# A change to a kernel

A Trainium2 kernel in raw Bass. Each change is traced through the code before it is run; then its result is given, and at the end why.

## The inputs

From the reference program:

~~~python
D_MODEL = 1024
BATCH = 1
SEQ = 1024
DEPTH = 1
DEC_BATCH = 8
DEC_SEQ = 4
PAST_LEN = 2048
PAGE_SIZE = 128
D_MIX = D_MODEL
D_A = D_MIX // 2
D_B = D_MIX - D_A
H_A = 4
DV_A = D_A // H_A
DK_A = DV_A // 2
H_B = 4
DH_B = D_B // H_B
CONV_W = 4
CHUNK = 64
Q_BLOCK = 128
PLE_DIM = 256
EPS = 1e-6
D_IN = 4 * D_A + 3 * D_B
SPLITS = [D_A, 2 * D_A, 3 * D_A, 4 * D_A, 4 * D_A + D_B, 4 * D_A + 2 * D_B]
kernel_name = "hymba_diffattn_mlstm_step"
~~~

The reference program's inputs, by name, type and shape:

~~~text
x_prompt: float32 [1, 1024, 1024]
x_sample: float32 [8, 4, 1024]
cache_k: float32 [1, 160, 128, 4, 128]
cache_v: float32 [1, 160, 128, 4, 128]
state_conv: float32 [1, 8, 3, 512]
state_C: float32 [1, 8, 4, 128, 128]
state_n: float32 [1, 8, 4, 128]
state_m: float32 [1, 8, 4]
page_table: int32 [8, 16]
p_prompt: float32 [1, 1, 1024, 256]
p_sample: float32 [1, 8, 4, 256]
norm_pre_g: float32 [1, 1024]
norm_post_g: float32 [1, 1024]
w_in: float32 [1, 1024, 3584]
lam_q1: float32 [1, 64]
lam_k1: float32 [1, 64]
lam_q2: float32 [1, 64]
lam_k2: float32 [1, 64]
attn_norm_g: float32 [1, 512]
conv_w: float32 [1, 4, 512]
conv_b: float32 [1, 512]
w_q_b: float32 [1, 4, 128, 128]
w_k_b: float32 [1, 4, 128, 128]
w_v_b: float32 [1, 4, 128, 128]
w_if: float32 [1, 1536, 8]
b_if: float32 [1, 8]
mlstm_norm_g: float32 [1, 512]
mlstm_skip: float32 [1, 512]
w_out: float32 [1, 1024, 1024]
ple_w: float32 [1, 256, 1024]
ple_gate_w: float32 [1, 1024, 1024]
ple_norm_g: float32 [1, 1024]
~~~

## The kernel

This version passes the check below. Parts that the changes do not touch are left out, as marked.

~~~python
import concourse.bass as bass
from concourse import mybir
from contextlib import ExitStack
F32 = mybir.dt.float32
F32R = mybir.dt.float32r
I32 = mybir.dt.int32
BF16 = mybir.dt.bfloat16
ALU = mybir.AluOpType
ACT = mybir.ActivationFunctionType
AX = mybir.AxisListType
P = 128
D = 1024
H = 4
DH = 128
SEQ = 1024
NSEQ, STEPS = 8, 4
SMP = NSEQ * STEPS
TOK = SEQ + SMP
KC = D // P
NT = 28
CH = SEQ // P
# ... lines 22 to 27 left out
PLE = 256
EPS = 1e-6
# ... lines 30 to 32 left out
KSCALE = DH ** -0.5
QSCALE = 64 ** -0.5
PARAMS = 11
QA, KA, VA, ZA, XB, OB, ZB = (4 * n for n in range(7))
HALF = SEQ // 2
FIRST = HALF + SMP
# ... lines 39 to 44 left out
XT = [(t * P, P) for t in range(CH)] + [(SEQ, SMP)]
HEAD = [0, 1, 2, 3, 8, 4, 5, 6, 7]
# ... lines 47 to 57 left out
TILES = [7, 6, 5, 4, 3, 2, 1, 0]
# ... lines 59 to 62 left out
BATCHES, PACK = 2, 4
# ... lines 64 to 83 left out
    before, now = PARTS[u - 1] if 1 <= u <= UNITS else 0, PARTS[u] if u < UNITS else 0
# ... lines 85 to 92 left out
for pos in range(POSITIONS):
# ... lines 94 to 100 left out
    elif n < len(COST):
        n = KEY_STEPS + (len(COST) - KEY_STEPS) * (pos - first + 1) // (VALUES_END - first + 1)
    elif n < STEPS_OF_DECODE and pos % 2:
        n += 1
    DECODED.append(n)
assert DECODED[-1] == STEPS_OF_DECODE
VALUES_BEFORE = [sum(VALUE_STEP[m] < DECODED[CH + PHASES * u] for m in range(KEY_STEPS)) for u in range(UNITS)]
KORDER = [0, 1, 2, 3, 4, 6, 7, 5]
def at(u, phase):
    return CH + PHASES * u + phase
# ... lines 111 to 117 stand in the diff
    return 0 if i in (4, 6) else 7
def back_bank(i):
    return 1 if 4 <= i < CH - 1 else 6
def back_unit(i):
# ... lines 122 to 132 left out
def program(nc, io):
    ctx = ExitStack()
    with ctx:
# ... lines 136 to 139 left out
        ps = ctx.enter_context(nc.psum_tensor("ps", [P, 8, 512], F32))
        ident = sb("ident", [P, P])
# ... lines 142 to 144 left out
        place_pack = sb("place_pack", [P, BATCHES, P])
        mask_pack = sb("mask_pack", [P, 48])
        small = sb("small", [P, 160])
        sumsq, rstd, mhalf = small[:, 0:9], small[:, 16:25], small[:, 32:33]
# ... lines 149 to 168 left out
        def tok(tile, t0, n, rows=slice(0, P)):
            if t0 >= SEQ:
                return U0[rows, tile, HALF + t0 - SEQ:HALF + t0 - SEQ + n]
            return U0[rows, tile, t0:t0 + n] if t0 < HALF else U1[rows, tile, t0 - HALF:t0 - HALF + n]
        u1_end = (nc.sbuf_base + 31) // 32 * 32
        u1_base = u1_end - NT * HALF * 4
        u0_base = u1_base - NT * FIRST * 4
        top = [u1_end]
        def place(name, shape, dt=F32, offset=None):
            size = 2 if dt == BF16 else 4
            for n in shape[1:]:
                size *= n
            size = (size + 31) // 32 * 32
            if offset is None:
                offset = top[0]
                top[0] += size
            return nc.alloc_sbuf_tensor_at(name, shape, dt, offset=offset)
        Caug = place("Caug", [P, H, DH + 1])
        GT = place("GT", [P, P])
        base = top[0]
# ... lines 189 to 249 left out
        on = place("on", [P, 2, 512])
# ... lines 251 to 253 left out
        S = [None, place("S1", [P, PAST + SMP])]
# ... lines 255 to 263 left out
        weights_in = top[0]
        Kr = place("Kr", [P, GROUPS, 512])
        S[0] = place("S0", [P, PAST + SMP])
        kTs = place("kTs", [P, 2, H, GP * PAGE])
        assert top[0] <= base + 2 * KC * (FIRST + HALF) * 4, top[0]
        top[0] = base + 2 * KC * (FIRST + HALF) * 4
        rest_of_tail = top[0]
        Vr = place("Vr", [P, GROUPS, 512])
        q8 = place("q8", [P, NSEQ, H, 32])
        assert top[0] <= nc.sbuf_usable_end, top[0]
        top[0] = u0_base + XB * FIRST * 4
        vtok = place("vtok", [P, CH, 512])
        AO = place("AO", [P, BATCHES, DH])
        assert top[0] <= u0_base + ZB * FIRST * 4
        pp = place("pp", [P, 2, 2, SEQ], offset=u1_base + XB * HALF * 4)
        ktok = place("ktok", [P, CH, 512], offset=u1_base + XB * HALF * 4)
# ... lines 280 to 287 stand in the diff
        prow = place("prow", [P, PLE])
        pTt = place("pTt", [P, 2, P])
        plew = place("plew", [P, 2, D])
        assert top[0] <= nc.sbuf_usable_end, top[0]
        r0 = place("r0", [P, NT, FIRST], F32R, offset=u0_base)
        r1 = place("r1", [P, NT, HALF], F32R, offset=u1_base)
        def rtok(tile, t0, n):
            if t0 >= SEQ:
                return r0[:, tile, HALF + t0 - SEQ:HALF + t0 - SEQ + n]
            return r0[:, tile, t0:t0 + n] if t0 < HALF else r1[:, tile, t0 - HALF:t0 - HALF + n]
        rows = [place(f"rows{n}", [P, D], offset=u0_base + VA * FIRST * 4 + n * D * 4) for n in range(2)]
# ... lines 299 to 308 left out
        wgate_k = [wgate[k // half_k][:, k % half_k, :] for k in range(KC)]
        wgate_lo_k = [wgate_lo[k // half_k][:, k % half_k, :] for k in range(KC)]
        names = """masks_ready gpre_in sumsq_ready rstd_ready h_ready hT_ready hhi_ready hlo_ready whi_ready wlo_ready
# ... lines 312 to 319 left out
            row_min pexp w_done wT_ready wT_stored pv_ready psq prs on_ready onT_ready a_done wgate_in
            y_ready y_x prow_T prow_stored pw_ready x1T_ready gate_ready gate_sig t_done out_ready
            params_in out_sample out_state mean_ready w_step soft_step hist_in row_sq row_rs
# ... lines 323 to 333 stand in the diff
            for n, name in enumerate(steps.split()):
                signal[name], done[name] = (steps_done, 1), (steps_done, n + 1)
        x_in = [sem("x_in0"), sem("x_in1")]
# ... lines 337 to 342 left out
        row_in = [sem(f"row_in{n}") for n in range(3)]
        row_out = [sem(f"row_out{n}") for n in range(3)]
        pr_in = sem("pr_in")
# ... lines 346 to 356 left out
        def _(sp):
            def put(name, out, in_, **more):
                sp.dma_start(out, in_, **more).then_inc(s[name], 16)
            sp.dma_start(gpre, io["norm_pre_g"][0:1, :].broadcast_to([P, D])).then_inc(s["gpre_in"], 16)
            xs = io["x_sample"].rearrange("b t d -> (b t) d")
            def load_x(o):
                t0, n = XT[HEAD[o]]
                src = io["x_prompt"][0, t0:t0 + n, :] if HEAD[o] < CH else xs
                if o >= 2:
                    sp.wait_ge(s["h_ready"], o - 1)
                sp.dma_start(xrow[0:n, o % 2, :], src).then_inc(x_in[o % 2], 16)
# ... lines 368 to 383 left out
            for n, name in enumerate(("lam_q1", "lam_k1", "lam_q2", "lam_k2")):
                sp.dma_start(lamv[:, 64 * n:64 * n + 64], io[name][0:1, :].broadcast_to([P, 64])).then_inc(s["params_in"], 16)
# ... lines 386 to 396 left out
            sp.wait_ge(*done["lam_ready"])
# ... lines 398 to 408 left out
            sp.wait_ge(*done["s_nout"])
# ... lines 410 to 414 left out
            sp.wait_ge(*done["wg_stored"])
# ... lines 416 to 453 left out
            for pos in range(POSITIONS):
# ... lines 455 to 465 left out
                if turn_at == 0:
                    sp.wait_ge(*done["krow_stored"])
                    put("out_sample", io["k_sample"][0].rearrange("b t h d -> (b t) (h d)"), kS[:, :])
                if turn_at == 1:
                    sp.wait_ge(*done["vrow_stored"])
                    put("out_sample", io["v_sample"][0].rearrange("b t h d -> (b t) (h d)"), vS[:, :])
                if turn_at == 2:
                    sp.wait_ge(*done["last3_stored"])
                    put("out_sample", io["conv_prompt"][0, 0], xbP[:, :])
                if 3 <= turn_at < 3 + NSEQ:
                    b = turn_at - 3
                    sp.wait_ge(*done["xbrow_stored"])
                    put("out_sample", io["conv_sample"][0, b], xbS[STEPS * b + 1:STEPS * b + STEPS, :])
                if turn_at == 12:
                    sp.wait_ge(*done["state_stored"])
# ... lines 481 to 484 left out
                if turn_at == 14:
                    put("out_state", io["m_prompt"][0, 0].rearrange("(h o) -> h o", o=1), mcol[:, CH:CH + 1])
# ... lines 487 to 491 left out
                    sp.wait_ge(s["v_used"], VALUES_BEFORE[u])
                    sp.dma_start(wout[:, 2 * n:2 * n + 2, :], out_w[:, 2 * n:2 * n + 2, :]).then_inc(wout_in[n], 16)
            sp.wait_ge(s["vt_ready"], CH)
# ... lines 495 to 514 stand in the diff
            sp.wait_ge(*done["as_done"])
            gate_w = io["ple_gate_w"][0].rearrange("(k p) n -> p k n", p=P)
            for n in range(2):
# ... lines 518 to 532 stand in the diff
            sp.wait_ge(s["out_state"], 48)
            for n in range(2):
# ... lines 535 to 541 stand in the diff
            nc.gpsimd.memset(ones[:, :], 1.0).then_inc(s["zero_ready"], 1)
            nc.gpsimd.memset(mhalf, -0.5).then_inc(s["zero_ready"], 1)
            nc.gpsimd.memset(eps, EPS).then_inc(s["zero_ready"], 1)
            pool.wait_ge(s["zero_ready"], 4)
            nc.gpsimd.affine_select(out=ident[:, :], in_=ident[:, :], compare_op=ALU.not_equal, fill=1.0, base=0,
                                    pattern=[[-1, P]], channel_multiplier=1).then_inc(*signal["ident_ready"])
            def root(mean, out, wait, count, done):
                rows, cols = out.shape
                pool.wait_ge(*wait)
                nc.gpsimd.tensor_tensor(out, mean, eps[0:rows, :].broadcast_to([rows, cols]), ALU.add
                                        ).then_inc(s["mean_ready"], 1)
                pool.wait_ge(s["mean_ready"], count)
                nc.gpsimd.tensor_tensor(out, out, mhalf[0:rows, :].broadcast_to([rows, cols]), ALU.pow
                                        ).then_inc(*(s[done], 1) if done in s else signal[done])
# ... lines 556 to 559 left out
            nc.gpsimd.memset(place_pack[:, :, :], 0.0).then_inc(s["zero_ready"], 1)
# ... lines 561 to 563 left out
            nc.gpsimd.iota(iot[:, 0:1], pattern=[[0, 1]], base=0, channel_multiplier=1).then_inc(s["iota_ready"], 1)
            nc.gpsimd.iota(iot[:, 4:8], pattern=[[1, STEPS]], base=1, channel_multiplier=0).then_inc(s["iota_ready"], 1)
            nc.gpsimd.iota(iot[:, 8:12], pattern=[[8, PACK]], base=0, channel_multiplier=0).then_inc(s["iota_ready"], 1)
# ... lines 567 to 569 left out
            def own_columns(b, m):
                own = place_pack[:, b, :].rearrange("p (h s) -> p h s", h=H)[:, :, 16 * b:16 * b + 16]
                own = own.rearrange("p h (j t) -> p h j t", j=PACK)
# ... lines 573 to 582 left out
            nc.gpsimd.affine_select(out=seqmask, in_=seqmask, compare_op=ALU.is_ge, fill=0.0,
                                    base=STEPS - 1, pattern=[[STEPS, NSEQ]], channel_multiplier=-1
# ... lines 585 to 589 left out
            nc.gpsimd.affine_select(out=map_scale[:, 0:1], in_=map_scale[:, 0:1], compare_op=ALU.is_ge, fill=0.0,
                                    base=63, pattern=[[0, 1]], channel_multiplier=-1).then_inc(s["masks_ready"], 1)
            nc.gpsimd.affine_select(out=map_scale[:, 1:2], in_=map_scale[:, 1:2], compare_op=ALU.is_ge, fill=0.0,
                                    base=-64, pattern=[[0, 1]], channel_multiplier=1).then_inc(s["masks_ready"], 1)
# ... lines 594 to 596 left out
            pool.wait_ge(*done["lam_ready"])
# ... lines 598 to 607 left out
            def chunk(i):
                hf, t0 = divmod(i, H)
# ... lines 610 to 626 left out
            for m in range(2):
                for j in range(PACK):
                    own = q8[:, :, :, 8 * j + 4 * m:8 * j + 4 * m + 4].rearrange("p (b j) h t -> p b j h t", b=BATCHES)
                    nc.gpsimd.tensor_scalar(own[:, :, j, :, :], new_q[:, :, j, :, :], map_scale[:, m:m + 1], 0.0,
                                            ALU.mult, ALU.add).then_inc(s["q8_ready"], 1)
            pool.wait_ge(s["bo_done"], CH)
            pool.wait_ge(s["C_done"], CH)
            pool.wait_ge(*done["xbrow_ready"])
            nc.gpsimd.memset(mask_w[:, :], 0.0).then_inc(*signal["mask_w_zero"])
            pool.wait_ge(*done["mask_w_zero"])
            nc.gpsimd.affine_select(out=mask_w[:, PART - P:PART], in_=mask_w[:, PART - P:PART], compare_op=ALU.is_ge,
                                    fill=NEG, base=0, pattern=[[-1, P]], channel_multiplier=1
                                    ).then_inc(*signal["mask_w_ready"])
# ... lines 640 to 652 left out
            def heads_root(i):
# ... lines 654 to 659 left out
                nc.gpsimd.tensor_tensor(d2, d2, sq, ALU.add).then_inc(s["den_sq"], 1)
                pool.wait_ge(s["den_sq"], 2 * i + 2)
                nc.gpsimd.tensor_tensor(rs, d2, mhalf.broadcast_to([P, H]), ALU.pow).then_inc(s["prs"], 1)
            for pos in range(POSITIONS):
# ... lines 664 to 666 left out
                for n in range(DECODED[pos - 1] if pos else 0, DECODED[pos]):
                    q = FIRST_VALUES.index(n) if n in FIRST_VALUES else VALUES_AT.get(n - 1, KEY_STEPS) + 4
                    if q < VALUES_BY_SP:
                        value_pages(q)
# ... lines 671 to 679 stand in the diff
                hf, first = h_cols(HEAD[o])
                n = XT[HEAD[o]][1]
                act.wait_ge(s["hT_ready"], o + 1)
                for b in range(2):
# ... lines 684 to 687 left out
            def square_x(o):
                t, n = HEAD[o], XT[HEAD[o]][1]
# ... lines 690 to 692 left out
                nc.scalar.activation(square[0:n, :], xrow[0:n, o % 2, :], ACT.Square, scale=D ** -0.5,
                                     accum_out=sumsq[0:n, t:t + 1]).then_inc(s["sumsq_ready"], 1)
# ... lines 695 to 699 left out
            def evict(e):
# ... lines 701 to 704 left out
                if e == 2 * NT:
                    act.wait_ge(*done["s_bo"])
# ... lines 707 to 733 left out
            def copy(out, in_, name, fn=ACT.Copy, **more):
                nc.scalar.activation(out, in_, fn, **more).then_inc(*(s[name], 1) if name in s else signal[name])
# ... lines 736 to 802 left out
            for h in range(H):
                last = nc.scalar.activation(E[0:SMP, h, 0:DH], nd[0:SMP, h, 0:DH], ACT.Square, scale=DH ** -0.5,
                                            accum_out=ss4[0:SMP, h:h + 1])
# ... lines 806 to 869 left out
            act.wait_ge(*done["state_ready"])
            for b in range(2):
                last = nc.scalar.activation(Caug[:, 2 * b:2 * b + 2, :].rearrange("p h d -> p (h d)"), ps[:, 6 + b, 0:258], ACT.Copy,
                                            scale=KSCALE)
            last.then_inc(*signal["state_stored"])
            act.wait_ge(*done["krow_ready"])
            copy(kS[:, :], ps[0:SMP, 4, :], "krow_stored")
            act.wait_ge(*done["vrow_ready"])
            copy(vS[:, :], ps[0:SMP, 5, :], "vrow_stored")
            act.wait_ge(*done["xbrow_ready"])
            copy(xbS[:, :], ps[0:SMP, 6, :], "xbrow_stored")
            act.wait_ge(*done["last3_ready"])
# ... lines 882 to 892 left out
            def decode(n):
# ... lines 894 to 905 left out
                if n == MERGE_STEP:
                    act.wait_ge(*done["as_T_ready"])
                    nc.scalar.activation(AO[:, 0, :], ps[:, 2, 0:P], ACT.Square, scale=DH ** -0.5, accum_out=ss4[:, 0:1]
                                         ).then_inc(*signal["as_norm"])
                if n == MERGE_STEP + 1:
                    act.wait_ge(*done["as_hrs"])
# ... lines 912 to 920 left out
            def head_exp(u):
                i = u // H
                n, slot = (tile_of(u) + 1) * P, u % (2 * H)
                for m in range(2):
                    act.wait_ge(s["row_min"], 2 * PARTS_BEFORE[u + 1] - 1 + m)
                    row = pp[:, u % 2, m, 0:n]
                    if u >= 2 * H and m == 0:
                        act.wait_ge(s["prs"], i - 1)
                    nc.scalar.activation(row, row, ACT.Exp, bias=st[:, slot, m:m + 1], scale=-1.0,
                                         accum_out=st[:, slot, 2 + m:3 + m]).then_inc(s["pexp"], 1)
# ... lines 931 to 936 left out
            def heads_square(i):
# ... lines 938 to 942 left out
                for h in range(H):
                    nc.scalar.activation(on[:, i % 2, h * P:(h + 1) * P], ps[:, pv_bank(i), h * P:(h + 1) * P], ACT.Square,
                                         scale=(DH * EPS) ** -0.5, accum_out=si[:, i % 2, h:h + 1]).then_inc(s["psq"], 1)
            def attend(u, phase):
# ... lines 947 to 952 left out
                if phase == 2 and u >= 5 and u % H == 1:
                    heads_square(u // H - 1)
                if phase == 2 and two(u):
# ... lines 956 to 965 stand in the diff
                k = KORDER[n]
                act.wait_ge(wout_in[k // 2], 16)
                if n == 0:
# ... lines 969 to 974 left out
                copy(wh_k[k][:, :], wout[:, k, :], "w_hi", scale=ag[:, k:k + 1] if k < H else 1.0)
            for pos in range(POSITIONS):
# ... lines 977 to 980 left out
                if pos in (at(28, 1), at(28, 3)):
                    cat_part((pos - at(28, 1)) // 2)
                if pos in WH_AT:
                    wh_part(WH_AT[pos])
                for n in range(DECODED[pos - 1] if pos else 0, DECODED[pos]):
                    decode(n)
            def x1_part(j):
# ... lines 988 to 1030 stand in the diff
            def store_lo(o):
                hf, first = h_cols(HEAD[o])
                n = XT[HEAD[o]][1]
                dve.wait_ge(s["hhi_ready"], o + 1)
# ... lines 1035 to 1039 left out
            def scale_x(o):
                t, n = HEAD[o], XT[HEAD[o]][1]
# ... lines 1042 to 1084 left out
            nc.vector.tensor_scalar(row_4, lam, 1.0, -0.25, ALU.add, ALU.mult).then_inc(s["lam_sum"], 1)
            dve.wait_ge(s["lam_sum"], 9)
            nc.vector.tensor_scalar(sign, iof[:, 2:3], row_4, 1.0, ALU.mult, ALU.add).then_inc(s["lam_sum"], 1)
# ... lines 1088 to 1090 left out
            nc.vector.scalar_tensor_tensor(out=own_row, in0=rowmask, scalar=iof[:, 1:2], in1=rowmask, op0=ALU.mult,
                                           op1=ALU.add).then_inc(s["lam_sum"], 1)
# ... lines 1093 to 1097 left out
            last.then_inc(*signal["lam_ready"])
# ... lines 1099 to 1103 left out
            nc.vector.tensor_copy(wvT[:, :, :], ps[:, 4, :].rearrange("p (h t) -> p h t", h=H)).then_inc(*signal["wvT_stored"])
# ... lines 1105 to 1110 left out
            last.then_inc(*signal["wg_stored"])
            fill()
            dve.wait_ge(s["u_stored"], 8)
            nc.vector.tensor_copy(xpad[:, :, :, 3:7], tok(slice(XB, XB + H), SEQ, SMP).rearrange("p h (b t) -> p h b t", t=STEPS)
                                  ).then_inc(*signal["xpad_new"])
            dve.wait_ge(*done["hist_stored"])
            dve.wait_ge(*done["xpad_new"])
# ... lines 1118 to 1273 left out
            nc.vector.tensor_tensor(z, z, boS[:, :].rearrange("p (h t) -> p h t", h=H), ALU.mult).then_inc(*signal["s_bo"])
# ... lines 1275 to 1418 left out
            def own_values(b):
                dve.wait_ge(s["v_used"], IN_BATCH * (b + 1))
                dve.wait_ge(s["coef_ready"], b + 1)
                for j in range(PACK):
                    out, own = ps[:, 3, j * DH:(j + 1) * DH], coef[:, PACK * b + j:PACK * b + j + 1]
# ... lines 1424 to 1453 left out
            def head_rows(u, c):
# ... lines 1455 to 1462 left out
                for m in range(2):
# ... lines 1464 to 1467 left out
                    if not last:
                        nc.vector.tensor_scalar(pp[:, u % 2, m, first:first + k], score_part(m, k), -QSCALE, -LOWEST,
                                                ALU.mult, ALU.min, accum_out=least).then_inc(s["row_min"], 1)
# ... lines 1471 to 1475 left out
            def head_weights(u):
# ... lines 1477 to 1483 left out
                nc.vector.scalar_tensor_tensor(out=pp[:, u % 2, 0, 0:n], in0=pp[:, u % 2, 1, 0:n], scalar=ratio,
                                               in1=pp[:, u % 2, 0, 0:n], op0=ALU.mult, op1=ALU.add).then_inc(s["w_done"], 1)
# ... lines 1486 to 1491 left out
            def heads_gate(i):
# ... lines 1493 to 1495 left out
                nc.vector.tensor_tensor(z, z, ps[:, back_bank(i), :].rearrange("p (h t) -> p h t", h=H), ALU.mult
                                        ).then_inc(s["a_done"], 1)
# ... lines 1498 to 1516 left out
            def cat_rest(j):
                t0, n = OT[j]
# ... lines 1519 to 1523 left out
            def weight_rest(n, w, lo, before, scale=None):
                k = KORDER[n]
                dve.wait_ge(s["w_hi"], before + n + 1)
                if scale is not None and k < H:
                    nc.vector.scalar_tensor_tensor(out=lo[k], in0=w[k], scalar=scale[:, k:k + 1],
                                                   in1=wh_k[k][:, :].bitcast(F32), op0=ALU.mult, op1=ALU.subtract
                                                   ).then_inc(s["w_lo"], 1)
                else:
                    low(lo[k], w[k], wh_k[k][:, :]).then_inc(s["w_lo"], 1)
            for pos in range(POSITIONS):
                if pos < CH:
                    values_out(pos)
                else:
                    if pos == CH:
                        dve.wait_ge(*done["mask_w_ready"])
# ... lines 1539 to 1541 left out
                if pos in WL_AT:
                    weight_rest(WL_AT[pos], wout_k, wout_lo_k, 0, ag)
# ... lines 1544 to 1546 left out
            def x1_rest(j):
                t0, n = OT[j]
                dve.wait_ge(s["x1T_hi"], j + 1)
                for b in range(2):
# ... lines 1551 to 1559 stand in the diff
                    dve.wait_ge(s["y_x"], j)
                nc.vector.scalar_tensor_tensor(out=sg[0:n, :], in0=ps[0:n, b:b + 2, :].rearrange("p a b -> p (a b)"),
                                               scalar=rstd[0:n, j:j + 1], in1=gpost[0:n, :], op0=ALU.mult, op1=ALU.mult
                                               ).then_inc(s["row_step"], 1)
                dve.wait_ge(s["row_step"], j + 1)
# ... lines 1565 to 1588 stand in the diff
            def turn_h(o):
                t, n = HEAD[o], XT[HEAD[o]][1]
                pe.wait_ge(s["h_ready"], o + 1)
                if o >= 2:
                    pe.wait_ge(s["hlo_ready"], o - 1)
                for k in range(KC):
                    last = nc.tensor.transpose(ps[:, 4 + 2 * (o % 2) + k // 4, (k % 4) * P:(k % 4) * P + n],
                                               hrow[0:n, o % 2, k * P:(k + 1) * P], ident[0:n, 0:n])
                last.then_inc(s["hT_ready"], 1)
            def mm(out, lhsT, rhs, start=True, stop=True, **more):
                return nc.tensor.matmul(out, lhsT, rhs, start=start, stop=stop, **more)
# ... lines 1600 to 1604 left out
            def piece(p):
                w, part = p // 2, p % 2
# ... lines 1607 to 1620 left out
                for k in ks:
                    w_hi, w_lo = whi[:, w % 2, k, :], wlo[:, w % 3, k, :]
# ... lines 1623 to 1643 left out
            nc.tensor.transpose(ps[:, 4, 0:32], vrow[0:32, :], ident[0:32, 0:32]).then_inc(*signal["vecT_ready"])
# ... lines 1645 to 1661 left out
            pe.wait_ge(*done["wvT_stored"])
# ... lines 1663 to 1674 left out
            pe.wait_ge(*done["wg_stored"])
# ... lines 1676 to 1756 left out
            def chunk(i):
                hf, t0 = i // H, i % H * P
# ... lines 1759 to 1843 left out
            for bank, tile, t0, n, name in ((4, KA, SEQ, SMP, "krow_ready"), (5, VA, SEQ, SMP, "vrow_ready"),
                                            (6, XB, SEQ, SMP, "xbrow_ready"), (7, XB, SEQ - 3, 3, "last3_ready")):
# ... lines 1846 to 1918 left out
            def decode(n):
# ... lines 1920 to 1933 left out
                if n == MERGE_STEP + 1:
                    pe.wait_ge(*done["as_n2"])
                    turn(ps[:, 3, 0:P], AO[:, 1, :], "as_T2")
            def prompt_keys_and_values(t):
                if t < 2:
                    pe.wait_ge(*done[("krow_stored", "vrow_stored")[t]])
                    pe.wait_ge(*done[("xbrow_stored", "last3_stored")[t]])
# ... lines 1941 to 1959 left out
            def head_turn(u, c):
                first, k = part_of(u, c)
                if c == 0:
                    pe.wait_ge(s["w_done"], u + 1)
                    if u >= 5 and u % H == 1 and early(u // H - 1):
                        pe.wait_ge(s["a_done"], u // H)
# ... lines 1966 to 1982 left out
            def heads_back(i):
# ... lines 1984 to 1986 left out
                else:
                    pe.wait_ge(s["a_done"], i)
# ... lines 1989 to 2004 left out
            def by_weights(j, bank, w, fresh, name, parts=range(KC)):
                t0, n = OT[j]
                for part in parts:
                    k = KORDER[part]
                    if fresh is not None:
                        pe.wait_ge(s["w_lo"], fresh + part + 1)
                    hi = rtok(k, t0, n)
                    lo = rtok((ZA, ZB)[k // H] + k % H, t0, n)
                    w_hi, w_lo = wh_k[k][:, :], w[k]
                    for step, (rows_in, weights) in enumerate(((hi, w_hi), (hi, w_lo), (lo, w_hi))):
                        for c in range(2):
                            last = mm(ps[0:n, bank + c, :], rows_in, weights[:, c * 512:(c + 1) * 512],
                                      part == 0 and step == 0, part == KC - 1 and step == 2)
                if parts[-1] == KC - 1:
                    last.then_inc(s[name], 1)
            def project_out(j, parts=range(KC)):
                pe.wait_ge(s["cat_lo"], j + 1)
# ... lines 2022 to 2027 stand in the diff
                        pe.wait_ge(s["row_step"], j - 1)
                by_weights(j, 2 * (j % 2), wout_lo_k, 0 if j == 0 else None, "y_ready", parts)
            for pos in range(POSITIONS):
# ... lines 2031 to 2038 left out
                for n in range(DECODED[pos - 1] if pos else 0, DECODED[pos]):
                    decode(n)
                if pos in OUT_AT:
                    project_out(0, OUT_AT[pos])
# ... lines 2043 to 2089 stand in the diff
        ("v_sample", (1, NSEQ, STEPS, H, DH)), ("conv_sample", (1, NSEQ, 3, H * DH)),
        ("C_sample", (1, NSEQ, H, DH, DH)), ("n_sample", (1, NSEQ, H, DH)), ("m_sample", (1, NSEQ, H))]
def kernel(**inputs):
# ... lines 2093 to 2096 left out
    arrays, io = {}, {}
    for name, a in inputs.items():
        a = np.ascontiguousarray(a)
        arrays[f"in_{name}"] = a
        io[name] = nc.dram_tensor(f"in_{name}", a.shape, mybir.dt.from_np(a.dtype), kind="ExternalInput").ap()
    for name, shape in OUTS:
        io[name] = nc.dram_tensor(f"out_{name}", shape, F32, kind="ExternalOutput").ap()
# ... lines 2104 to 2106 left out
~~~

## The check

Each version is built for the chip and then run in the instruction-level simulator with its race detector on. The run must end, and the outputs must be finite and agree with the reference within bounds. A version can fail by a data race, a semaphore race, a deadlock, NaN or inf, wrong values, a read of memory that it has not written, or a refusal by the build. The simulator fills memory that was never written with NaN and refuses most reads of bytes that still belong to an earlier tile. The race detector takes semaphore waits and drains, with what follows from them, as order. Queue order serves between TensorE's matmuls and transposes, except in the row-tile case below; on another engine it does not order a compute instruction's write after an earlier compute instruction's read, whatever the distance. It also counts as data races, when nothing orders them, two engines on one PSUM bank and 32-partition quadrant, reads included; two matmuls from different row tiles of one tiling mode into one bank and quadrant; and two Pool instructions in which different Q7 cores both read or both write the same 16 partitions, the cores being counted from each operand's start partition. A wait on an engine's compute instruction covers its earlier compute instructions. Most reads of SBUF or PSUM bytes last written under another tensor's name are refused, padding included.

## Change 1, to the kernel above

~~~diff
--- before.py
+++ after.py
@@ -111,7 +111,11 @@
 WH_AT = {at(31, 1): 0, at(31, 3): 1, at(32, 0): 2, at(32, 3): 3, at(33, 0): 4, at(34, 0): 5, at(34, 1): 6, at(35, 2): 7}
 WL_AT = {at(31, 3): 0, at(32, 0): 1, at(32, 1): 2, at(33, 0): 3, at(33, 1): 4, at(34, 0): 5, at(34, 1): 6, at(35, 2): 7}
 OUT_AT = {at(32, 3): range(0, 2), at(33, 2): range(2, 5), at(34, 2): range(5, 7), at(35, 2): range(7, 8)}
-OT = [XT[tile] for tile in TILES] + [XT[CH]]
+OWN = 7
+OT = [XT[tile] for tile in TILES]
+OT.insert(OWN, XT[CH])
+GATED = [OWN] + [j for j in range(9) if j != OWN]
+QUARTER = D // 4
 def early(i):
     return i < CH // 2
 def pv_bank(i):
@@ -280,8 +284,12 @@
         wh_k = [place(f"wh{k}", [P, D], F32R, offset=base + (12288 + 4096 * k if k < 5 else (8192, 0, 4096)[k - 5]))
                 for k in range(KC)]
         wout = place("wout", [P, KC, D], offset=weights_in)
-        assert base + KC * D * 4 <= weights_in and weights_in + KC * D * 4 <= rest_of_tail
+        assert base + KC * D * 4 + QUARTER * 4 <= weights_in and weights_in + KC * D * 4 <= rest_of_tail
         top[0] = rest_of_tail
+        own_sg = place("own_sg", [P, QUARTER], offset=u0_base + XB * FIRST * 4 + CH * 512 * 4)
+        own_gple = place("own_gple", [P, QUARTER], offset=base + KC * D * 4)
+        own_sum, own_rstd = small[:, 122:123], small[:, 123:124]
+        same_token = place_pack[:, 0, :]
         sg = place("sg", [P, D])
         junk = place("junk", [P, D], BF16)
         gple = place("gple", [P, D])
@@ -323,11 +331,12 @@
             row_step plew_in gpost_in den_sq w_hi w_lo cat_hi cat_lo x1T_hi x1T_lo""".split()
         s = {n: sem(n) for n in names}
         once = {"pe": """vecT_ready hist_ready nT_ready weights_T folded s_q_proj s_k_proj s_v_proj s_gates s_kvtok s_sqk s_GT
-            s_AB s_inter s_intra s_obT s_nrow s_hT state_ready krow_ready vrow_ready xbrow_ready last3_ready as_T_ready as_T2""",
+            s_AB s_inter s_intra s_obT s_nrow s_hT state_ready krow_ready vrow_ready xbrow_ready last3_ready as_T_ready as_T2
+            own_gate0 own_gate1 own_gate2 own_gate3 own_gate4 own_gate5 own_gate6 own_gate7 own_mean""",
                 "act": """lam_exp vec_ready hist_stored n_stored qkT_stored wqk_stored s_q_stored s_k_stored s_vaug
-            s_E s_nd_scaled s_sq s_nout state_stored krow_stored vrow_stored xbrow_stored last3_stored as_norm as_n2""",
-                "dve": """lam_ready wvT_stored wg_stored xpad_new s_kw s_arg s_W s_nd s_hn s_bo as_done""",
-                "pool": """ident_ready s_rs mask_w_zero mask_w_ready as_hrs"""}
+            s_E s_nd_scaled s_sq s_nout state_stored krow_stored vrow_stored xbrow_stored last3_stored as_norm as_n2 own_sig own_sq""",
+                "dve": """lam_ready wvT_stored wg_stored xpad_new s_kw s_arg s_W s_nd s_hn s_bo as_done same_token own_t own_mean_out own_scaled""",
+                "pool": """ident_ready s_rs mask_w_zero mask_w_ready as_hrs own_rs"""}
         signal, done = {}, {}
         for engine, steps in once.items():
             steps_done = sem(f"{engine}_once")
@@ -495,20 +504,39 @@
             sp.wait_ge(s["v_used"], VALUES_BEFORE[28])
             put("gpost_in", gpost[:, :], io["norm_post_g"][0:1, :].broadcast_to([P, D]))
             pin = io["p_sample"][0].rearrange("b t d -> (b t) d")
-            def y_rows(q):
-                t0, n = OT[q % 9]
-                return io["y_prompt"][0, t0:t0 + n, :] if q % 9 < CH else io["y_sample"].rearrange("b t d -> (b t) d")
+            def out_of(q):
+                return q if q < 9 else GATED[q - 9]
+            def transfers(q):
+                return 4 if q == 9 else 1
+            def moved(q):
+                return 16 * sum(transfers(n) for n in range(q % 3, q + 1, 3))
+            def row_pairs(q, dram):
+                t0, n = OT[out_of(q)]
+                if q == 9:
+                    return [(rows[0][SMP * c:SMP * (c + 1), 0:QUARTER], dram[:, c * QUARTER:(c + 1) * QUARTER])
+                            for c in range(4)]
+                return [(rows[q % 3][0:n, :], dram if n == SMP else dram[t0:t0 + n, :])]
+            ys = io["y_sample"].rearrange("b t d -> (b t) d")
             def load_rows(q):
-                t0, n = OT[q % 9]
-                src = y_rows(q) if q >= 9 else io["x_prompt"][0, t0:t0 + n, :] if q < CH else xs
+                o = out_of(q)
+                own = OT[o][1] == SMP
                 if q >= 3:
-                    sp.wait_ge(row_out[q % 3], 16 * (q // 3))
-                sp.dma_start(rows[q % 3][0:n, :], src).then_inc(row_in[q % 3], 16)
-            def load_p(j):
-                t0, n = OT[j]
-                if j >= 1:
-                    sp.wait_ge(s["prow_T"], j)
-                sp.dma_start(prow[0:n, :], io["p_prompt"][0, 0, t0:t0 + n, :] if j < CH else pin).then_inc(pr_in, 16)
+                    sp.wait_ge(row_out[q % 3], moved(q - 3))
+                if q >= 9:
+                    sp.wait_ge(row_out[o % 3], moved(o))
+                    src = ys if own else io["y_prompt"][0]
+                else:
+                    src = xs if own else io["x_prompt"][0]
+                for row, dram in row_pairs(q, src):
+                    sp.dma_start(row, dram).then_inc(row_in[q % 3], 16)
+            def store_rows(q):
+                for row, dram in row_pairs(q, ys if OT[out_of(q)][1] == SMP else io["y_prompt"][0]):
+                    sp.dma_start(dram, row).then_inc(row_out[q % 3], 16)
+            def load_p(g):
+                t0, n = OT[GATED[g]]
+                if g >= 1:
+                    sp.wait_ge(s["prow_T"], g)
+                sp.dma_start(prow[0:n, :], io["p_prompt"][0, 0, t0:t0 + n, :] if n == P else pin).then_inc(pr_in, 16)
             for q in range(3):
                 load_rows(q)
             sp.wait_ge(s["a_done"], CH)
@@ -518,15 +546,20 @@
                 put("wgate_in", wgate[n][:, :, :], gate_w[:, n * half_k:(n + 1) * half_k, :])
             put("plew_in", plew[:, :, :], io["ple_w"][0].rearrange("(k p) n -> p k n", p=P))
             put("plew_in", gple[:, :], io["ple_norm_g"][0:1, :].broadcast_to([P, D]))
+            for c in range(4):
+                put("plew_in", own_gple[SMP * c:SMP * (c + 1), :],
+                    io["ple_norm_g"][0:1, c * QUARTER:(c + 1) * QUARTER].broadcast_to([SMP, QUARTER]))
             load_p(0)
             for q in range(18):
                 if q < 9:
                     sp.wait_ge(s["y_x"], q + 1)
+                    if q == 8:
+                        load_p(1)
                 else:
-                    if q < 17:
-                        load_p(q - 8)
+                    if q < 16:
+                        load_p(q - 7)
                     sp.wait_ge(s["out_ready"], q - 8)
-                sp.dma_start(y_rows(q), rows[q % 3][0:OT[q % 9][1], :]).then_inc(row_out[q % 3], 16)
+                store_rows(q)
                 if 3 <= q + 2 < 18:
                     load_rows(q + 2)
             sp.wait_ge(s["out_sample"], 16 * (NSEQ + 6))
@@ -535,7 +568,7 @@
                 sp.wait_ge(k_out[n], 16 * CH // 2)
             sp.wait_ge(s["out_v_prompt"], 16 * CH)
             for n in range(3):
-                sp.wait_ge(row_out[n], 16 * 6)
+                sp.wait_ge(row_out[n], moved(15 + n))
         @block.gpsimd
         def _(pool):
             nc.gpsimd.memset(ident[:, :], 0.0).then_inc(s["zero_ready"], 1)
@@ -671,9 +704,13 @@
                     if n == MERGE_STEP:
                         root(ss4[:, 0:1], rs4[:, 0:1], done["as_norm"], 11 + CH, "as_hrs")
             means = 11 + CH
-            for q in range(18):
-                j, n = q % 9, OT[q % 9][1]
-                root(sumsq[0:n, j:j + 1], rstd[0:n, j:j + 1], (s["row_sq"], q + 1), means + q + 1, "row_rs")
+            for q in range(9):
+                n = OT[q][1]
+                root(sumsq[0:n, q:q + 1], rstd[0:n, q:q + 1], (s["row_sq"], q + 1), means + q + 1, "row_rs")
+            root(own_sum, own_rstd, done["own_mean_out"], means + 10, "own_rs")
+            for q in range(10, 18):
+                j = GATED[q - 9]
+                root(sumsq[:, j:j + 1], rstd[:, j:j + 1], (s["row_sq"], q), means + q + 1, "row_rs")
         @block.scalar
         def _(act):
             def store_hi(o):
@@ -956,10 +993,10 @@
                     head_exp(u)
             def cat_part(j):
                 t0, n = OT[j]
-                if j < CH:
-                    act.wait_ge(s["a_done"], j + 1)
+                if j == OWN:
+                    act.wait_ge(*done["as_done"])
                 else:
-                    act.wait_ge(*done["as_done"])
+                    act.wait_ge(s["a_done"], min(j + 1, CH))
                 nc.scalar.activation(rtok(slice(0, H), t0, n), tok(slice(ZA, ZA + H), t0, n), ACT.Copy)
                 nc.scalar.activation(rtok(slice(H, 2 * H), t0, n), tok(slice(ZB, ZB + H), t0, n), ACT.Copy).then_inc(s["cat_hi"], 1)
             def wh_part(n):
@@ -988,43 +1025,64 @@
                 t0, n = OT[j]
                 act.wait_ge(s["x1T_ready"], j + 1)
                 for b in range(2):
-                    last = nc.scalar.activation(rtok(slice(4 * b, 4 * b + 4), t0, n),
+                    last = nc.scalar.activation((tok if j == OWN else rtok)(slice(4 * b, 4 * b + 4), t0, n),
                                                 ps[:, 4 + b, :].rearrange("p (k t) -> p k t", k=4)[:, :, 0:n], ACT.Copy)
                 last.then_inc(s["x1T_hi"], 1)
-            def square_rows(q, src):
-                n = OT[q % 9][1]
-                if q >= 1:
-                    act.wait_ge(s["row_sq"], q)
+            def square_rows(j, squared, src):
+                n = OT[j][1]
+                if squared:
+                    act.wait_ge(s["row_sq"], squared)
                 nc.scalar.activation(junk[0:n, :], src, ACT.Square, scale=D ** -0.5,
-                                     accum_out=sumsq[0:n, q % 9:q % 9 + 1]).then_inc(s["row_sq"], 1)
+                                     accum_out=sumsq[0:n, j:j + 1]).then_inc(s["row_sq"], 1)
+            def p_store(g):
+                n = OT[GATED[g]][1]
+                act.wait_ge(s["prow_T"], g + 1)
+                if g >= 1:
+                    act.wait_ge(s["pw_ready"], g)
+                copy(pTt[:, :, 0:n], ps[:, 6, 0:2 * P].rearrange("p (k t) -> p k t", k=2)[:, :, 0:n], "prow_stored")
+            def gate_high(part):
+                if part == 0:
+                    act.wait_ge(s["wgate_in"], 32)
+                copy(wh_k[KORDER[part]][:, :], wgate_k[KORDER[part]], "w_hi")
             for j in range(9):
                 act.wait_ge(s["y_ready"], j + 1)
                 b = 2 * (j % 2)
-                square_rows(j, ps[0:OT[j][1], b:b + 2, :].rearrange("p a b -> p (a b)"))
-                if j + 2 < 9:
+                if j == 8:
+                    gate_high(0)
+                    p_store(0)
+                    gate_high(1)
+                square_rows(j, j, ps[0:OT[j][1], b:b + 2, :].rearrange("p a b -> p (a b)"))
+                if j + 2 < 9 and j + 2 != OWN:
                     cat_part(j + 2)
-                if j == 8:
-                    act.wait_ge(s["wgate_in"], 32)
-                    for k in KORDER:
-                        copy(wh_k[k][:, :], wgate_k[k], "w_hi")
-                x1_part(j)
-            def p_store(j):
-                n = OT[j][1]
-                act.wait_ge(s["prow_T"], j + 1)
-                if j >= 1:
-                    act.wait_ge(s["pw_ready"], j)
-                copy(pTt[:, :, 0:n], ps[:, 6, 0:2 * P].rearrange("p (k t) -> p k t", k=2)[:, :, 0:n], "prow_stored")
-            p_store(0)
-            for j in range(9):
-                n, b = OT[j][1], 2 * ((j + 1) % 2)
-                act.wait_ge(s["gate_ready"], j + 1)
-                if j >= 1:
-                    act.wait_ge(s["out_ready"], j)
-                copy(sg[0:n, :], ps[0:n, b:b + 2, :].rearrange("p a b -> p (a b)"), "gate_sig", ACT.Sigmoid)
-                if j + 1 < 9:
-                    p_store(j + 1)
-                act.wait_ge(s["t_done"], j + 1)
-                square_rows(9 + j, sg[0:n, :])
+                elif j + 2 == OWN:
+                    cat_part(OWN)
+                if j < 8:
+                    x1_part(j)
+            for part in range(2, 4):
+                gate_high(part)
+            act.wait_ge(s["pw_ready"], 1)
+            copy(own_sg[:, :], ps[:, 7, 0:QUARTER], "own_sig", ACT.Sigmoid)
+            p_store(1)
+            gate_high(4)
+            act.wait_ge(*done["own_t"])
+            nc.scalar.activation(junk[:, 0:QUARTER], own_sg[:, :], ACT.Square, scale=D ** -0.5, accum_out=own_sum
+                                 ).then_inc(*signal["own_sq"])
+            for part in range(5, KC):
+                gate_high(part)
+            for i in range(CH):
+                j, b = GATED[i + 1], 2 * ((i + 1) % 2)
+                act.wait_ge(s["gate_ready"], i + 1)
+                if i >= 1:
+                    act.wait_ge(s["out_ready"], i + 1)
+                else:
+                    act.wait_ge(s["y_x"], 9)
+                copy(sg[:, :], ps[:, b:b + 2, :].rearrange("p a b -> p (a b)"), "gate_sig", ACT.Sigmoid)
+                if i == 1:
+                    x1_part(8)
+                if i + 2 < 9:
+                    p_store(i + 2)
+                act.wait_ge(s["t_done"], i + 1)
+                square_rows(j, 9 + i, sg[:, :])
         @block.vector
         def _(dve):
             dve.wait_ge(s["gpre_in"], 16)
@@ -1551,9 +1609,19 @@
                     last = low(rtok(slice((ZA, ZB)[b], (ZA, ZB)[b] + H), t0, n), ps[:, 4 + b, :].rearrange("p (k t) -> p k t", k=4)[:, :, 0:n],
                                rtok(slice(4 * b, 4 * b + 4), t0, n))
                 last.then_inc(s["x1T_lo"], 1)
+            dve.wait_ge(*done["as_T2"])
+            for c in range(4):
+                last = nc.vector.tensor_reduce(same_token[:, SMP * c:SMP * (c + 1)],
+                                               ident[:, :].rearrange("p (q t) -> p t q", q=4), AX.X, ALU.add)
+            last.then_inc(*signal["same_token"])
+            def gate_low(part):
+                dve.wait_ge(*done[f"own_gate{part}"])
+                weight_rest(part, wgate_k, wgate_lo_k, KC)
             for j in range(9):
                 n, b = OT[j][1], 2 * (j % 2)
                 x = rows[j % 3][0:n, :]
+                if j == 8:
+                    gate_low(0)
                 dve.wait_ge(s["row_rs"], j + 1)
                 dve.wait_ge(row_in[j % 3], 16 * (j // 3 + 1))
                 if j >= 1:
@@ -1565,24 +1633,47 @@
                 nc.vector.tensor_tensor(x, x, sg[0:n, :], ALU.add).then_inc(s["y_x"], 1)
                 if j + 2 < 9:
                     cat_rest(j + 2)
-                if j == 8:
-                    for k in range(KC):
-                        weight_rest(k, wgate_k, wgate_lo_k, KC)
-                x1_rest(j)
-            for j in range(9):
-                n, q = OT[j][1], 9 + j
-                x = rows[q % 3][0:n, :]
-                dve.wait_ge(s["plew_in"], 32)
-                dve.wait_ge(s["gate_sig"], j + 1)
-                dve.wait_ge(s["pw_ready"], j + 1)
-                nc.vector.tensor_tensor(sg[0:n, :], sg[0:n, :], ps[0:n, 4:6, :].rearrange("p a b -> p (a b)"), ALU.mult
+                if j < OWN:
+                    x1_rest(j)
+            for part in range(1, 5):
+                gate_low(part)
+            dve.wait_ge(*done["own_sig"])
+            dve.wait_ge(s["pw_ready"], 1)
+            nc.vector.tensor_tensor(own_sg[:, :], own_sg[:, :], ps[:, 7, QUARTER:2 * QUARTER], ALU.mult
+                                    ).then_inc(*signal["own_t"])
+            for part in range(5, KC):
+                gate_low(part)
+            dve.wait_ge(s["plew_in"], 16 * 6)
+            def own_mean():
+                dve.wait_ge(*done["own_mean"])
+                nc.vector.tensor_copy(own_sum, ps[:, 7, 0:1]).then_inc(*signal["own_mean_out"])
+            def own_out():
+                dve.wait_ge(*done["own_rs"])
+                nc.vector.scalar_tensor_tensor(out=own_sg[:, :], in0=own_sg[:, :], scalar=own_rstd, in1=own_gple[:, :],
+                                               op0=ALU.mult, op1=ALU.mult).then_inc(*signal["own_scaled"])
+                dve.wait_ge(*done["own_scaled"])
+                dve.wait_ge(row_in[0], 16 * (3 + 4))
+                x = rows[0][:, 0:QUARTER]
+                nc.vector.tensor_tensor(x, x, own_sg[:, :], ALU.add).then_inc(s["out_ready"], 1)
+            for i in range(CH):
+                j, q = GATED[i + 1], 10 + i
+                x = rows[q % 3][:, :]
+                landed = 16 * (q // 3 + 1) + 48 * (q % 3 == 0)
+                if i == 1:
+                    x1_rest(8)
+                dve.wait_ge(s["gate_sig"], i + 1)
+                dve.wait_ge(s["pw_ready"], i + 2)
+                nc.vector.tensor_tensor(sg[:, :], sg[:, :], ps[:, 4:6, :].rearrange("p a b -> p (a b)"), ALU.mult
                                         ).then_inc(s["t_done"], 1)
-                dve.wait_ge(s["row_rs"], q + 1)
-                nc.vector.scalar_tensor_tensor(out=sg[0:n, :], in0=sg[0:n, :], scalar=rstd[0:n, j:j + 1], in1=gple[0:n, :],
+                if i == 0:
+                    own_mean()
+                    own_out()
+                dve.wait_ge(s["row_rs"], q)
+                nc.vector.scalar_tensor_tensor(out=sg[:, :], in0=sg[:, :], scalar=rstd[:, j:j + 1], in1=gple[:, :],
                                                op0=ALU.mult, op1=ALU.mult).then_inc(s["row_step"], 1)
-                dve.wait_ge(s["row_step"], q + 1)
-                dve.wait_ge(row_in[q % 3], 16 * (q // 3 + 1))
-                nc.vector.tensor_tensor(x, x, sg[0:n, :], ALU.add).then_inc(s["out_ready"], 1)
+                dve.wait_ge(s["row_step"], q)
+                dve.wait_ge(row_in[q % 3], landed)
+                nc.vector.tensor_tensor(x, x, sg[:, :], ALU.add).then_inc(s["out_ready"], 1)
         @block.tensor
         def _(pe):
             pe.wait_ge(*done["ident_ready"])
@@ -2022,6 +2113,8 @@
                 if parts[0] == 0:
                     if j == 0:
                         pe.wait_ge(s["a_done"], CH - 1)
+                    if j == 8:
+                        pe.wait_ge(s["a_done"], CH)
                     if j == 1:
                         pe.wait_ge(*done["as_done"])
                     if j >= 2:
@@ -2043,47 +2136,84 @@
             def turn_x1(j):
                 n = OT[j][1]
                 pe.wait_ge(s["y_x"], j + 1)
-                if j >= 1:
+                if j == 8:
+                    pe.wait_ge(s["t_done"], 1)
+                elif j >= 1:
                     pe.wait_ge(s["x1T_lo"], j)
                 for k in range(KC):
                     last = turn(ps[:, 4 + k // 4, (k % 4) * P:(k % 4) * P + n], rows[j % 3][0:n, k * P:(k + 1) * P])
                 last.then_inc(s["x1T_ready"], 1)
-            def turn_p(j):
-                n = OT[j][1]
-                pe.wait_ge(pr_in, 16 * (j + 1))
-                if j >= 1:
-                    pe.wait_ge(s["prow_stored"], j)
+            def turn_p(g):
+                n = OT[GATED[g]][1]
+                pe.wait_ge(pr_in, 16 * (g + 1))
+                if g >= 1:
+                    pe.wait_ge(s["prow_stored"], g)
                 for k in range(2):
                     last = turn(ps[:, 6, k * P:k * P + n], prow[0:n, k * P:(k + 1) * P])
                 last.then_inc(s["prow_T"], 1)
-            def gate(j):
-                pe.wait_ge(s["x1T_lo"], j + 1)
-                if j < 2:
-                    pe.wait_ge(s["row_step"], 8 + j)
+            def own_gate():
+                pe.wait_ge(s["x1T_hi"], OWN + 1)
+                pe.wait_ge(s["wgate_in"], 32)
+                for part in range(KC):
+                    k = KORDER[part]
+                    for c in range(4):
+                        last = mm(ps[SMP * c:SMP * (c + 1), 7, 0:QUARTER], tok(k, SEQ, SMP),
+                                  wgate_k[k][:, c * QUARTER:(c + 1) * QUARTER], part == 0, part == KC - 1)
+                    last.then_inc(*signal[f"own_gate{part}"])
+            def own_embed():
+                pe.wait_ge(s["prow_stored"], 1)
+                pe.wait_ge(s["plew_in"], 16 * 6)
+                for k in range(2):
+                    for c in range(4):
+                        last = mm(ps[SMP * c:SMP * (c + 1), 7, QUARTER:2 * QUARTER], pTt[:, k, 0:SMP],
+                                  plew[:, k, c * QUARTER:(c + 1) * QUARTER], k == 0, k == 1)
+                last.then_inc(s["pw_ready"], 1)
+            def own_mean():
+                pe.wait_ge(*done["own_sq"])
+                pe.wait_ge(*done["same_token"])
+                mm(ps[:, 7, 0:1], same_token, own_sum).then_inc(*signal["own_mean"])
+            def gate(i):
+                j = GATED[i + 1]
+                pe.wait_ge(s["x1T_lo"], i + 1)
+                if i < 2:
+                    pe.wait_ge(s["row_step"], 8 + i)
                 else:
-                    pe.wait_ge(s["gate_sig"], j - 1)
-                by_weights(j, 2 * ((j + 1) % 2), wgate_lo_k, KC if j == 0 else None, "gate_ready")
-            def embed(j):
-                n = OT[j][1]
-                pe.wait_ge(s["prow_stored"], j + 1)
-                pe.wait_ge(s["plew_in"], 32)
-                if j == 0:
-                    pe.wait_ge(s["x1T_lo"], 9)
+                    pe.wait_ge(s["gate_sig"], i - 1)
+                by_weights(j, 2 * ((i + 1) % 2), wgate_lo_k, KC if i == 0 else None, "gate_ready")
+            def embed(i):
+                pe.wait_ge(s["prow_stored"], i + 2)
+                if i == 0:
+                    pe.wait_ge(s["x1T_hi"], OWN + 1)
+                elif i == 1:
+                    pe.wait_ge(s["x1T_lo"], CH)
                 else:
-                    pe.wait_ge(s["t_done"], j)
+                    pe.wait_ge(s["t_done"], i)
                 for k in range(2):
                     for c in range(2):
-                        last = mm(ps[0:n, 4 + c, :], pTt[:, k, 0:n], plew[:, k, c * 512:(c + 1) * 512], k == 0, k == 1)
+                        last = mm(ps[:, 4 + c, :], pTt[:, k, :], plew[:, k, c * 512:(c + 1) * 512], k == 0, k == 1)
                 last.then_inc(s["pw_ready"], 1)
             pe.wait_ge(s["row_min"], 2 * PARTS_BEFORE[UNITS])
-            for j in range(9):
-                if j + 1 < 9:
-                    project_out(j + 1)
+            for j in range(7):
+                project_out(j + 1)
                 turn_x1(j)
-            for j in range(9):
-                turn_p(j)
-                gate(j)
-                embed(j)
+            project_out(8, range(0, KC // 2))
+            turn_x1(OWN)
+            project_out(8, range(KC // 2, KC))
+            turn_p(0)
+            own_gate()
+            own_embed()
+            turn_p(1)
+            embed(0)
+            gate(0)
+            turn_p(2)
+            own_mean()
+            gate(1)
+            turn_x1(8)
+            embed(1)
+            for i in range(2, CH):
+                turn_p(i + 1)
+                gate(i)
+                embed(i)
 OUTS = [("y_prompt", (1, SEQ, D)), ("y_sample", (NSEQ, STEPS, D)), ("k_prompt", (1, 1, SEQ, H, DH)),
         ("v_prompt", (1, 1, SEQ, H, DH)), ("conv_prompt", (1, 1, 3, H * DH)), ("C_prompt", (1, 1, H, DH, DH)),
         ("n_prompt", (1, 1, H, DH)), ("m_prompt", (1, 1, H)), ("k_sample", (1, NSEQ, STEPS, H, DH)),
~~~

### Trace

1. The diff, hunk by hunk.
- `OT` puts the sample at index 7 and tile 0 at index 8; `GATED = [7,0,1,2,3,4,5,6,8]`.
- New buffers: `own_sg` at AO's offset, `own_gple` after `wh_k`, columns 122 and 123 of `small`, and `same_token` over `place_pack[:, 0, :]`.
- New once-steps are added for pe, act, dve and pool.
- SP: `load_rows`, `store_rows` and `load_p` are rewritten; transfer 9 is four DMAs into `rows[0]`; the final waits use `moved`.
- Pool: the roots split into 9, one own, and 8.
- ACT: `cat_part`, `x1_part`, squares, `gate_high` and own sigmoid/square; `x1_part(8)` moves to i = 1.
- DVE: `same_token`, `gate_low`, own steps; `x1_rest(8)` moves to i = 1.
- PE: `project_out(8)` splits; own matmuls go to bank 7; `turn_x1(8)` moves after `gate(1)`.

2. Are the once-counters in listed order? PE emits `own_gate0..7` and then `own_mean`, after `as_T2`. ACT emits `own_sig`, then `own_sq`. DVE emits `same_token`, `own_t`, `own_mean_out`, `own_scaled` after `as_done`. Pool emits `own_rs` after `as_hrs`. Each matches its list.

3. Pool counts. The first nine roots need `mean_ready` at means+1..9, the own root means+10, and q = 10..17 means+11..18. Each increments once, so the counts match. For q = 10 the wait is `row_sq` 10, which ACT reaches at i = 0 (nine earlier plus one). DVE waits `row_rs` q: 10 at i = 0, 17 at i = 7. These agree.

4. Bank 7. `own_gate` writes four 32-partition outputs, columns 0:256, one quadrant each. Does `own_embed` with start at k = 0 spoil them? The Trainium skill's PSUM page says a first matmul clears written bits, not data, over the bank and quadrant; the gate sums are already complete, so they survive. ACT reads after `pw_ready` 1, DVE reads after `own_sig`, and PE writes `ps[:, 7, 0:1]` after `own_sq`, which itself follows `own_t`. The DVE copy waits `own_mean`. No two engines overlap there. Earlier attention uses are behind `a_done` CH, waited in `project_out(8)`.

5. Own arithmetic. `same_token[p, m]` is 1 where p mod 32 equals m mod 32, so the matmul sums the four quarter sums of one token. Each is scaled by 1/D through the Square, so the mean is right. `same_token` overwrites `place_pack` after `as_T2`, a PE step later than the merge. `own_sg` is AO's 1024 bytes, and its first write follows PE's `as_T2` through `pw_ready` 1. `own_gple` is filled by four DMAs of 32 partitions, after `as_done`, with `plew_in` 96 waited before use. What the omitted lines place near it is not printed.

6. Start-up order. DVE at j = 8 runs `gate_low(0)`, needing `own_gate0` and `w_hi` 9. PE reaches `own_gate` after `turn_x1(7)` (`y_x` 8, `x1T_lo` 7) and both halves of `project_out(8)` (`cat_lo` 9, from DVE at j = 6). ACT does `gate_high(0)` after `y_ready` 9, when no matmul still reads the old `wh_k`. `p_store(0)` needs `turn_p(0)`, whose load was issued before the loop. `turn_p(1)` needs `load_p(1)`, issued after `y_x` 9, which DVE gives before `gate_low(1)`. `gate_high(4)` follows `p_store(1)`, and DVE's `gate_low(4)` waits on it without blocking PE. No cycle is found.

7. Later `p` loads. At q = 15, `load_p(8)` waits `prow_T` 8, from `turn_p(7)` at PE i = 6, which needs `load_p(7)` from q = 14. Row 15 is already loaded at q = 13. This closes.

8. Row slots: does a new load into `rows[q % 3]` wait for the transpose that still reads the slot? `load_rows(q + 2)` is issued after the store of q and reuses the slot of q - 1.
- q = 7: `load_rows(9)` fills `rows[0]`, last read by `turn_x1(6)`. SP has waited `y_x` 8, and DVE ran `x1_rest(6)` before it, which follows `x1T_hi` 7 and thus the transpose. Ordered.
- q = 8: `load_rows(10)` fills `rows[1]`, read by `turn_x1(7)`. SP has waited `y_x` 9, which follows DVE's wait on `own_gate0`, issued on PE after `turn_x1(7)`. Ordered.
- q = 9: `load_rows(11)` fills `rows[2]`, holding row 8, read by `turn_x1(8)` through `rows[j % 3][0:n, ...]` with 8 % 3 = 2.

9. The q = 9 case in full. Before that load SP has waited: `load_p(2)` on `prow_T` 2; `out_ready` 1; then in `load_rows(11)`, `row_out[2]` at `moved(8)` = 48; and, with o = GATED[2] = 1, `row_out[1]` at `moved(1)` = 16. The `row_out[2]` wait shows only that row 8's store to DRAM has finished reading.

10. Does `out_ready` 1 follow `turn_x1(8)`? It comes from DVE's `own_out()` at i = 0. That needs `own_rs`, hence `own_mean` on PE. PE's order is `turn_p(2)`, `own_mean()`, `gate(1)`, `turn_x1(8)`: the transpose comes after `own_mean` and a whole gate product. DVE's `x1_rest(8)`, the step that depends on this transpose, is at i = 1, after `own_out`. So `out_ready` 1 never implies the transpose.

11. Does the reverse order exist? `turn_x1(8)` waits `y_x` 9 and `t_done` 1 only; `gate(1)` waits `x1T_lo` 2 and `row_step` 9. None involves `row_in[2]`. So the DMA writing `rows[2]` with the y row for q = 11 and PE's read of x1 row 8 are unordered. The page on the core says engines synchronise only through semaphores. Since `gate(1)` is 48 matmuls long, the load may well land first and replace row 8 before PE transposes it.

12. Remaining slots. q = 10: `load_rows(12)` fills `rows[0]`, holding transfer 9, whose four stores are counted by `moved(9)` = 16·(3+4) = 112. DVE's wait for q = 12 is 16·5 + 48 = 128, which is 112 plus one load. Consistent. Final waits `moved(15)` = 144, `moved(16)` = `moved(17)` = 96 match.

13. Weighing. The counts, bank 7 and the deadlock questions close on printed lines. The one fault is the reload of `rows[2]`, with no wait on PE's late `turn_x1(8)`. No schedule supplies that order, so a race detector should flag it before any output comparison, whichever access lands first. The forecast is a data race in SBUF between SP's transfer 11 and the transpose.

Verdict before the run: it fails with a data race (chance of passing: 5 in 100).

### Result

The version failed with a data race.

~~~text
RaceCondition: Single-core race (core 0)
READ(rows2_149) without proper synchronization with prior op WRITE(rows2_149) that updates row_in2 to 64, but this READ only waited on row_in2 >= 48. The prior op is SDMA packets on HWDGE queue of SP (qSPDynamicHW) engines 0,1,2,3,4,5,6,7,8,9,10,11,12,13,14,15 (#351 on engine 0).
Prior Instruction I-3150 :  SP DMACopy wait:S[row_out1]>=16 out=[dt.float32@rows2_149_set:[[1024, 128], [1, 1024]]] in=[dt.float32@out_y_prompt_set+786432:[[1024, 128], [1, 1024]]] queue=qSPDynamicHW mode=Copy oob_is_err=True cce_op=AluOpType.bypass single_packet=False ant_dge_precooked=True  update:S[row_in2]+=16
Current Instruction I-14140 :  PE Matmult wait:S[t_done]>=1 out=[dt.float32@ps_set+2048:[[4096, 128], [1, 128]]] in=[dt.float32@ident_set:[[128, 128], [1, 128]], dt.float32@rows2_149_set:[[1024, 128], [1, 128]]] start_tensor_calc=True stop_tensor_calc=True is_transpose=True tile_size=(128, 128) tile_position=(0, 0) 
~~~

## Trying a fix

Steps 8 to 11 found this. I-3150 is `load_rows(11)`, whose increment takes `row_in2` from 48 to 64; I-14140 is `turn_x1(8)` reading `rows2_149`. SP needs `x1T_ready` 9 before reloading. Transfers 9 and 10 already have that order, so only `load_rows(11)` needs it.

~~~diff
--- before.py
+++ after.py
@@ -525,4 +525,6 @@
                 if q >= 9:
                     sp.wait_ge(row_out[o % 3], moved(o))
+                    if q == 11:
+                        sp.wait_ge(s["x1T_ready"], 9)
                     src = ys if own else io["y_prompt"][0]
                 else:
~~~

The ninth `x1T_ready` comes from `turn_x1(8)`, so the reload now follows its reads. SP cannot deadlock there: `load_p(2)` and `load_rows(10)` are already issued, and PE reaches the transpose through `gate(1)` and `t_done` 1 without transfer 11 or `load_p(3)`. Counts stay unchanged. The remaining risk is a fault hidden behind the first, chiefly in placement over left-out lines or in the own-token arithmetic. Chance of passing: 85 in 100.

The patched version passed the check.

The pass confirms that the ninth `x1T_ready` supplies the missing order and leaves no deadlock; the patched version was not run on a chip. It cures the fault and keeps the change. It puts transfer 11 after the late transpose, and SP's later transfers, `load_p(3)` among them, queue behind that wait. No other printed slot needs mending: from q = 12 the reused rows have no PE reader.

## Why change 1 failed

A finished store frees a slot from the store's own read, not by itself from another engine's; that follows from the ordering rule stated with the check. Before the change `x1_rest(8)` preceded DVE's first `out_ready`, so `out_ready` implied the transpose. The Trainium skill's architecture page says engines synchronise only through semaphores, so a chip could transpose the wrong row too; not run there.

The trace in hindsight. The forecast before the run was right, and steps 9 to 11 decided it. Step 6 is false in "without blocking PE": `gate(0)` passes `KC`, so `by_weights` waits `w_lo` 13 for part 4, which is `gate_low(4)`. No cycle follows, because `turn_p(1)`, which lets `p_store(1)` and `gate_high(4)` proceed, precedes `gate(0)` on PE. Step 11 is false in "None involves `row_in[2]`": `y_x` 9 follows DVE's wait on `row_in[2]` at 48, though none of those waits reaches 64. Step 5, the once-order in step 2 and the earlier uses of bank 7 in step 4 lean on left-out lines, so step 13 goes too far in saying that the counts and bank 7 close on printed lines. The patched version's pass, which leaves the bank 7 and own-row code alone, settles those doubts for the simulator.

To carry over. When a change moves a reader of a reused buffer later on its engine, check that some wait ahead of the reloading DMA still follows that read, directly or through other waits.
